# A change to a kernel

A Trainium2 kernel in raw Bass. Each change is traced through the code before it is run; then its result is given, and at the end why.

## The inputs

From the reference program:

~~~python
D_MODEL = 1024
BATCH = 1
SEQ = 512
DEPTH = 1
HEAD_DIM = 64
ATTN_GROUPS = ((128, 1), (512, 4), (2048, 16))
HEADS_PER_GROUP = 4
N_ATTN_HEADS = HEADS_PER_GROUP * len(ATTN_GROUPS)
ATTN_WIDTH = N_ATTN_HEADS * HEAD_DIM
ATTN_OUT_WIDTH = HEADS_PER_GROUP * HEAD_DIM
CONV_WIDTH = D_MODEL
CONV_K = 3
N_BUCKETS = 32
MAX_DISTANCE = 2048
N_EXPERTS = 32
TOP_K = 4
D_EXPERT = D_MODEL
SWIGLU_LIMIT = 7.0
SWIGLU_ALPHA = 1.702
MOE_BLOCK = 128
EPS = 1e-6
IN_SPLITS = (CONV_WIDTH, CONV_WIDTH, CONV_WIDTH, ATTN_WIDTH, ATTN_WIDTH, ATTN_WIDTH, D_MODEL, D_MODEL)
IN_WIDTH = sum(IN_SPLITS)
IN_CUTS = tuple(int(c) for c in np.cumsum(IN_SPLITS)[:-1])
kernel_name = "hybrid_gated_conv_dilated_attn_moe"
_drawn_inputs = setup_inputs
def setup_inputs(seed: int = 0) -> dict:
    key = jax.random.key(seed)
    ks = jax.random.split(key, 20)
    f32 = jnp.float32
    nrm = lambda k, shape, scale: jax.random.normal(k, shape, f32) * scale
    return {
        "x": nrm(ks[0], (BATCH, SEQ, D_MODEL), 1.0),
        "norm1_g": 1.0 + nrm(ks[1], (DEPTH, D_MODEL), 0.01),
        "w_in": nrm(ks[2], (DEPTH, D_MODEL, IN_WIDTH), D_MODEL ** -0.5),
        "q_norm_g": 1.0 + nrm(ks[3], (DEPTH, HEAD_DIM), 0.01),
        "k_norm_g": 1.0 + nrm(ks[4], (DEPTH, HEAD_DIM), 0.01),
        "rel_bias": nrm(ks[5], (N_BUCKETS, N_ATTN_HEADS), 0.1),
        "conv_w": nrm(ks[6], (DEPTH, CONV_K, CONV_WIDTH), CONV_K ** -0.5),
        "w_branch_conv": nrm(ks[7], (DEPTH, CONV_WIDTH, D_MODEL), CONV_WIDTH ** -0.5),
        "w_branch_attn": nrm(ks[8], (DEPTH, ATTN_OUT_WIDTH, D_MODEL), ATTN_OUT_WIDTH ** -0.5),
        "w_out": nrm(ks[9], (DEPTH, D_MODEL, D_MODEL), D_MODEL ** -0.5),
        "norm2_g": 1.0 + nrm(ks[10], (DEPTH, D_MODEL), 0.01),
        "w_router": nrm(ks[11], (DEPTH, D_MODEL, N_EXPERTS), D_MODEL ** -0.5),
        "b_router": nrm(ks[12], (DEPTH, N_EXPERTS), 0.01),
        "w_gate_up": nrm(ks[13], (DEPTH, N_EXPERTS, D_MODEL, 2 * D_EXPERT), D_MODEL ** -0.5),
        "b_gate_up": nrm(ks[14], (DEPTH, N_EXPERTS, 2 * D_EXPERT), 0.01),
        "w_down": nrm(ks[15], (DEPTH, N_EXPERTS, D_EXPERT, D_MODEL), D_EXPERT ** -0.5),
        "b_down": nrm(ks[16], (DEPTH, N_EXPERTS, D_MODEL), 0.01),
    }
def setup_inputs(seed=0):
    import zlib
    import numpy as np
    out = dict(_drawn_inputs(seed))
    spreads = {}
    factors = {'q_norm_g': 6.342, 'k_norm_g': 8.0, 'rel_bias': 2.986, 'b_gate_up': 8.0, 'b_down': 8.0}
    for name, (base, spread) in spreads.items():
        noise = np.random.default_rng([zlib.crc32(name.encode()), seed]).standard_normal(out[name].shape)
        drawn = base * np.exp(spread * noise) if base else spread * noise
        out[name] = __import__('jax').numpy.asarray(drawn.astype(out[name].dtype))
    for name, factor in factors.items():
        out[name] = (out[name] * factor).astype(out[name].dtype)
    return out
~~~

## The kernel

This version passes the check below. Parts that the changes do not touch are left out, as marked.

~~~python
import math
from contextlib import ExitStack
import numpy as np
import concourse.bass as bass
from concourse import mybir
F32 = mybir.dt.float32
F32R = mybir.dt.float32r
BF16 = mybir.dt.bfloat16
U32 = mybir.dt.uint32
ALU = mybir.AluOpType
ACT = mybir.ActivationFunctionType
AX = mybir.AxisListType
P = 128
D = 1024
S = 512
NB = S // P
KD = D // P
DH = 64
HPG = 4
NG = 3
NH = HPG * NG
QT = NH * DH // P
AW = NH * DH
# ... lines 24 to 32 left out
NSH = 2 * NB - 1
VEC = 2 * P
MAXOVER = S * TOPK // (P + 1)
# ... lines 36 to 38 left out
RAW = 3
# ... lines 40 to 44 left out
C_ID, C_TRI, C_BLK, C_ONE, C_IOTA = 0, 128, 256, 384, 512
# ... lines 46 to 49 left out
def constants():
# ... lines 51 to 54 left out
    c[:, C_BLK:C_BLK + P] = (p[:, None] // DH == p[None, :] // DH) / DH
# ... lines 56 to 62 left out
    c[:, C_SPARE] = S + p
# ... lines 64 to 86 left out
    for i in range(1, 4):
        order += [("gc", i), ("wbc", i)]
    order += [("ga", i) for i in range(4)]
    order += [("wo", i) for i in range(4)]
    return order
CHUNKS = weight_chunks()
NF = len(CHUNKS)
# ... lines 94 to 99 stand in the diff
    steps, unit = [], 0
    def units(n):
        nonlocal unit
        for _ in range(n):
            steps.append(("unit", unit))
            unit += 1
    for c in range(6):
        units(1)
        if c:
            steps.extend([("ss", 2 * c - 2), ("ss", 2 * c - 1)])
        units(1)
    units(1)
    steps.extend([("ss", 10), ("ss", 11)])
# ... lines 113 to 128 stand in the diff
def tile_events():
    ev = [("xT", k, k, "dve") for k in range(KD)]
    t = 0
    for kind, n in STEPS:
        if kind == "ss":
            ev.append(("ss", n, 4 + n % 4 if n < 10 else n % 2, "act"))
# ... lines 135 to 143 left out
        else:
            eng = {"cc": "act", "gc": "act", "ga": "act"}.get(name, "dve")
            ev += [(name, 2 * i + m, (t + m) % 4, eng) for m in range(2)]
            t += 2
    return ev
EVENTS = tile_events()
EV = {(kind, i): n for n, (kind, i, _, _) in enumerate(EVENTS)}
FREED = []
for _kind, _i, _bank, _eng in EVENTS:
    FREED.append((_eng, 1 + sum(e == _eng for e, _ in FREED)))
# ... lines 154 to 158 left out
for _n, _e in enumerate(EVENTS):
    BEFORE.append(max((m for m in range(_n) if EVENTS[m][2] == _e[2]), default=None))
def hybrid_block(nc, x, norm1_g, w_in, q_norm_g, k_norm_g, rel_bias, conv_w, w_branch_conv,
# ... lines 162 to 164 left out
    with ctx:
# ... lines 166 to 170 left out
        h2_dram = nc.dram_tensor("expert_inputs", (S, D), F32, kind="Internal").ap()
        slot_dram = nc.dram_tensor("slot_records", (P * NCOL, 2), U32, kind="Internal").ap()
        ps = ctx.enter_context(nc.psum_tensor("ps", [P, 8, 512], F32))
        cst = sb("cst", [P, C_END])
        small = sb("small", [P, 34 + KD])
        stat = sb("stat", [P, 32 + 4 * NB])
# ... lines 177 to 185 left out
        zT = sb("zT", [P, 2, KD, S], F32R)
        oT = sb("oT", [P, 2, 2, S], F32R)
        r1 = sb("r1", [P, 4 * D])
        r2 = sb("r2", [P, 6 * D])
        r3 = sb("r3", [P, 9 * 512])
        work = sb("work", [P, 4 * D])
        with nc.sbuf_tensor("hT", [P, 2, KD, S], F32R) as hT:
# ... lines 193 to 195 left out
        ident = cst[:, C_ID:C_ID + P]
        ones = cst[:, C_ONE:C_ONE + P]
        xin = r1[:, :].rearrange("p (b d) -> p b d", b=NB)
        v_sb = r1[:, 0:NB * AW].rearrange("p (b d) -> p b d", b=NB)
        t1 = r1[:, :].rearrange("p (k s) -> p k s", k=KD)
        h2 = xin
        xs = r1[:, 0:D]
        ysb = r1[:, D:2 * D]
        bdn = r1[:, 2 * D:3 * D]
        gT = r1[:, 3 * D:3 * D + P]
        qk = r2[:, :].rearrange("p (j s) -> p j s", j=2 * QT)
        ya = r2[:, 0:4 * D].rearrange("p (k s) -> p k s", k=KD)
        x2 = r2[:, 0:4 * D].rearrange("p (b d) -> p b d", b=NB)
        bk_sb = r2[0:BUCKETS + 1, 0:(NSH + 2) * VEC]
        vec_sb = r2[0:NH, (NSH + 2) * VEC:2 * (NSH + 2) * VEC]
        g2b = r2[:, 4 * D:5 * D]
        tail = r2[:, 4 * D:6 * D]
# ... lines 213 to 232 left out
        tb1 = r3[:, 0:HPG * NSH * P].rearrange("p (h n) -> p h n", h=HPG)
        tb23 = r3[:, HPG * NSH * P:].rearrange("p (h g n) -> p h g n", h=HPG, g=2)
        bpart = r3[0:3 * NE, 0:D].bitcast(BF16)
        braw = r3[0:3 * NE, D:3 * D]
        btmp = r3[0:3 * NE, 3 * D:4 * D].bitcast(BF16)
        lgT = r3[0:NE, D + MAXBLK * P // 2:D + MAXBLK * P // 2 + S]
# ... lines 239 to 246 stand in the diff
        act = work[:, 0:1024].rearrange("p (m n) -> p m n", m=2)
        g1b, u1b, sgb = work[:, 1024:1536], work[:, 1536:2048], work[:, 2048:2560]
        hot = work[:, 2560:3584].rearrange("p (e b n) -> p e b n", e=2, b=NB)
        byexp = work[:, 0:512].rearrange("p (b k e) -> p b k e", b=NB, k=TOPK)
        byoff = work[:, 512:1024].rearrange("p (b k e) -> p b k e", b=NB, k=TOPK)
        ov1 = work[:, 3072:3072 + MAXOVER * NE].rearrange("p (j e) -> p j e", e=NE)
        ov2 = work[:, 3584:3584 + MAXOVER * NE].rearrange("p (j e) -> p j e", e=NE)
        xTh, xTl = xT[:, 0:KD], xT[:, KD:2 * KD]
        aT = oT[:, :, :, :].rearrange("p a b (c n) -> p (a b c) n", n=P)
# ... lines 256 to 278 left out
        freed = {"act": sem("freed_act"), "dve": sem("freed_dve")}
        hi_ok = sem("hi_ok")
        squares_ok = sem("squares_ok")
        scores_pe, logits_ok, negmax_ok, exp_ok, recip_ok, probs_ok = [
            sem(n) for n in ("scores_pe", "logits_ok", "negmax_ok", "exp_ok", "recip_ok", "probs_ok")]
        probsT_pe, probsT_a, probsT_d = [sem(n) for n in ("probsT_pe", "probsT_a", "probsT_d")]
        values_pe, oT_hi, oT_lo = [sem(n) for n in ("values_pe", "oT_hi", "oT_lo")]
# ... lines 286 to 333 left out
        out_v = out[0:S].rearrange("(i b) d -> i b d", b=NB)
        h2_v = h2_dram.rearrange("(i b) d -> i b d", b=NB)
        def front_source(c):
            name, i = CHUNKS[c]
            cols = slice(256 * i, 256 * i + 256)
# ... lines 339 to 369 left out
        def toeplitz(head, g):
            v0 = 0 if g == 0 else NSH + g - 1
            nv = NSH if g == 0 else 1
            base = vec_dram[head:head + 1, VEC * v0:VEC * v0 + 1]
# ... lines 374 to 376 left out
        def _(sp):
# ... lines 378 to 387 left out
            for half in range(2):
                sp.dma_start(stage[32:33, DH * half:DH * half + DH], q_norm_g).then_inc(st_in, 16)
                sp.dma_start(stage[33:34, DH * half:DH * half + DH], k_norm_g).then_inc(st_in, 16)
            def load_front(c):
                if c >= RAW:
                    sp.wait_ge(split_lo, 2 * (c - RAW) + 2)
                dst = raw[:, c % RAW, :].rearrange("p (k n) -> p k n", k=2 if CHUNKS[c][0] == "wba" else KD)
                sp.dma_start(dst, front_source(c)).then_inc(rawin[c % RAW], 16)
# ... lines 396 to 398 left out
            sp.dma_start(vec_dram, vec_sb).then_inc(vec_out, 16)
            sp.wait_ge(vec_out, 16)
            for h in range(HPG):
                sp.dma_start(tb1[:, h, :].rearrange("p (v n) -> p v n", n=P), toeplitz(h, 0)).then_inc(tb_in, 16)
                for g in (1, 2):
                    sp.dma_start(tb23[:, h, g - 1:g, :], toeplitz(HPG * g + h, g)).then_inc(tb_in, 16)
# ... lines 405 to 411 stand in the diff
                    sp.wait_ge(merged_ok, KD)
                    for b in range(NB):
                        sp.dma_start(x2[:, b, :], x_v[:, b, :]).then_inc(x2_in, 16)
                    sp.dma_start(g2b, bass.AP(
                        norm2_g.tensor, norm2_g.offset, [[0, P], [1, D]])).then_inc(g2_in, 16)
                    sp.dma_start(wr_sb, w_router[0].rearrange("(k p) e -> p k e", p=P)).then_inc(wr_in, 16)
                    sp.dma_start(br_sb, bass.AP(b_router.tensor, b_router.offset, [[0, P], [1, NE]])).then_inc(wr_in, 16)
            def load_expert(g, c, e, first=False, what=None):
                dst, slot, _ = expert_raw(g, c)
# ... lines 421 to 423 left out
                if c < 8:
                    half, k0 = c // 4, 2 * (c % 4)
                    src = w_gate_up[0][bass.ds(e, 1)].rearrange("o (p k) (s n) -> p (o k s) n", p=P, s=2)[
                        :, 2 * k0:2 * k0 + 4, 512 * half:512 * half + 512]
                    dst = dst.rearrange("p (a n) -> p a n", a=4)
                else:
                    half, k0 = (c - 8) // 2, 2 * (c % 2)
                    src = w_down[0][bass.ds(e, 1)].rearrange("o (h p k) n -> p (o h) k n", h=2, p=P)[
                        :, half, k0:k0 + 2, :]
                    dst = dst.rearrange("p (k n) -> p k n", k=2)
                sp.dma_start(dst, src).then_inc(xraw_in[slot], 16)
# ... lines 435 to 465 left out
        def _(pe):
            def bank_free(ev):
                before = BEFORE[ev]
                if before is not None:
                    eng, n = FREED[before]
                    pe.wait_ge(freed[eng], n)
            def three(dst, a_hi, a_lo, b_hi, b_lo, start, stop):
                pe.matmul(dst, a_hi, b_hi, start=start, stop=False)
                pe.matmul(dst, a_hi, b_lo, start=False, stop=False)
                return pe.matmul(dst, a_lo, b_hi, start=False, stop=stop)
# ... lines 476 to 484 left out
            pe.transpose(ps[:, 7, 0:34 + KD], stage, ident[0:34 + KD, 0:34 + KD]).then_inc(pe_small, 1)
# ... lines 486 to 489 left out
            for k in range(KD):
                for b in range(NB):
                    last = pe.transpose(ps[:, k, P * b:P * b + P], xin[:, b, P * k:P * k + P], ident)
                last.then_inc(done, 1)
            def unit(n, tiles=(0, 1)):
                name, i = CHUNKS[n // 2]
                if 0 in tiles:
                    pe.wait_ge(split_lo, n + 1)
                wh, wl = w_hi[:, n % UN, :], w_lo[:, n % UN, :]
                h = n % 2
# ... lines 500 to 506 stand in the diff
                        c = slice(P * m, P * m + P)
                        for k in range(2):
                            last = three(ps[:, EVENTS[ev][2], :], wh[:, k, c], wl[:, k, c],
                                         oT[:, 0, k, :], oT[:, 1, k, :], k == 0, k == 1)
                    return last
                wh = wh.rearrange("p (k n) -> p k n", k=4)
                wl = wl.rearrange("p (k n) -> p k n", k=4)
                if name in ("v", "wo"):
                    src = hT if name == "v" else zT
                    for b in range(NB):
                        ev = EV[(name, 4 * i + b)]
                        if h == 0:
                            bank_free(ev)
                        for k in range(4):
# ... lines 521 to 523 left out
                            c = slice(P * b, P * b + P)
                            last = three(ps[:, EVENTS[ev][2], 0:256], src[:, 0, kk, c], src[:, 1, kk, c],
                                         wh[:, k, :], wl[:, k, :], kk == 0, kk == KD - 1)
                    return last
                src = zT if name == "wbc" else hT
                for m in tiles:
                    ev = EV[(name, 2 * i + m)]
                    if h == 0:
                        bank_free(ev)
                    for k in range(4):
                        kk = 4 * h + k
                        if m == 0:
                            pe.wait_ge(z_lo if name == "wbc" else freed["dve"], kk + 1)
                        c = slice(P * m, P * m + P)
                        last = three(ps[:, EVENTS[ev][2], :], wh[:, k, c], wl[:, k, c],
                                     src[:, 0, kk, :], src[:, 1, kk, :], kk == 0, kk == KD - 1)
                return last
            def square_sums(j):
                ev = EV[("ss", j)]
                bank_free(ev)
# ... lines 544 to 584 stand in the diff
                    unit(n, (1,) if ("half", n) in STEPS else (0, 1)).then_inc(used, 1)
                elif kind == "half":
                    unit(n, (0,))
                elif kind == "ss":
                    square_sums(n)
                elif kind == "S":
                    scores(n)
                elif kind == "T":
                    turn(n)
                elif kind == "PV":
                    values(n)
            pe.wait_ge(freed["dve"], FREED[EV[("wo", 4 * NB - 1)]][1])
            for k in range(KD):
                for b in range(NB):
                    last = pe.transpose(ps[:, k, P * b:P * b + P], x2[:, b, P * k:P * k + P], ident)
# ... lines 600 to 610 left out
            for b in range(NB):
                last = pe.transpose(ps[:, 1, NE * b:NE * b + NE], lgT[:, P * b:P * b + P], ident[0:NE, 0:NE])
# ... lines 613 to 634 left out
            pe.matmul(ps[:, 3, NE:2 * NE], nb_all, ident[0:NE, 0:NE], start=False, stop=True).then_inc(offsets_pe, 1)
            def turn_rows(half):
                for k in range(4):
                    last = pe.transpose(ps[:, bk_T + half, P * k:P * k + P],
                                        xs[:, 4 * half + k::KD], ident)
                last.then_inc(turned_pe, 1)
            def turn_act(half):
                for k in range(4):
                    last = pe.transpose(ps[:, bk_T + half, P * k:P * k + P], act[:, half, k::4], ident)
# ... lines 644 to 650 left out
            def gate_up(g, j):
                half, k = divmod(j, 8)
# ... lines 653 to 655 left out
                if k == 0:
                    for s in range(2):
                        pe.matmul(ps[:, base + s, :], sel[:, bass.ds(g, 1), :],
                                  bpart[:, D * s + 512 * half:D * s + 512 * half + 512],
# ... lines 660 to 684 left out
            for j in range(16):
                gate_up(0, j)
                if j == 3:
                    pe.wait_ge(gates_ok, 1)
                    pe.transpose(ps[:, bk_D, 0:P], gmat.rearrange("p b e -> p (b e)"), ident).then_inc(gT_pe, 1)
# ... lines 690 to 729 left out
        def _(sc):
            def split(n):
# ... lines 732 to 734 left out
                nc.scalar.activation(packed(w_hi, n), raw_unit(n, (n // 2) % RAW), ACT.Copy).then_inc(split_hi, 1)
            sc.wait_ge(eps_ok, 1)
            nc.scalar.activation(stat[:, 30:31], stat[:, 31:32], ACT.Sqrt)
            for b in range(NB):
# ... lines 739 to 741 left out
                nc.scalar.activation(work[:, 0:D] if b % 2 == 0 else work[:, D:2 * D], xin[:, b, :], ACT.Square,
                                     accum_out=stat[:, b:b + 1]).then_inc(ssq, 1)
            sc.wait_ge(ssq, NB)
            nc.scalar.activation(stat[:, 4:8], stat[:, 0:4], ACT.Sqrt, scale=1.0 / D,
                                 bias=stat[:, 31:32]).then_inc(rstd_s, 1)
            for j in range(5):
                w = min(512, (NSH + 2) * VEC - 512 * j)
                sc.wait_ge(pe_vec, j + 1)
                nc.scalar.activation(vec_sb[:, 512 * j:512 * j + w], ps[0:NH, j, 0:w], ACT.Copy).then_inc(vec_rd, 1)
# ... lines 751 to 753 left out
            for k in range(KD):
                sc.wait_ge(done, DONE[("xT", k)])
                nc.scalar.activation(hT[:, 0, k, :], ps[:, k, :], ACT.Copy, scale=small[:, k:k + 1]).then_inc(hi_ok, 1)
            for kind, n in STEPS:
                if kind == "unit":
                    if n + AHEAD < UF:
                        split(n + AHEAD)
                    name, i = CHUNKS[n // 2]
                    if name == "wba":
                        for m in range(4):
# ... lines 764 to 770 stand in the diff
                        continue
                    if name == "wo" and i == 3:
                        nc.scalar.activation(stat[:, 30:31], stat[:, 31:32], ACT.Sqrt)
                    if name == "wo":
                        for b in range(NB):
                            if i == 0 and b == 0:
                                sc.wait_ge(merged_lo, KD)
                            sc.wait_ge(freed["dve"], FREED[EV[("wo", NB * i + b)]][1])
                            if i or b:
                                sc.wait_ge(ssq, NB + NB * i + b)
                            nc.scalar.activation(work[:, 0:256], x2[:, b, 256 * i:256 * i + 256], ACT.Square,
                                                 accum_out=stat[:, 32 + NB * b + i:33 + NB * b + i]).then_inc(ssq, 1)
                        continue
                    for m in range(2):
                        t = 2 * i + m
                        if name in ("q", "k"):
                            j = t + (QT if name == "k" else 0)
                            ev = EV[(name, t)]
# ... lines 789 to 793 left out
                        if name == "cc":
                            ev = EV[(name, t)]
                            sc.wait_ge(used, n + 1)
                            if t == 0:
                                sc.wait_ge(freed["dve"], FREED[EV[("k", QT - 1)]][1])
                            if t >= 2:
                                sc.wait_ge(conv_ok, t - 1)
                            nc.scalar.activation(cu[:, m, :], ps[:, EVENTS[ev][2], :],
                                                 ACT.Copy).then_inc(freed["act"], 1)
                        if name == "cb":
                            sc.wait_ge(freed["dve"], FREED[EV[(name, t)]][1])
                            nc.scalar.activation(zT[:, 0, t, :], yv[:, m, :], ACT.Copy).then_inc(z_hi, 1)
                        if name in ("gc", "ga"):
                            ev = EV[(name, t)]
# ... lines 808 to 810 left out
                            elif name == "gc":
                                sc.wait_ge(freed["dve"], FREED[EV[("wbc", t - 2)]][1])
                            elif t < 2:
                                sc.wait_ge(freed["dve"], FREED[EV[("wbc", KD - 1)]][1])
                            else:
                                sc.wait_ge(merged_lo, t - 1)
                            nc.scalar.activation(cu[:, m, :], ps[:, EVENTS[ev][2], :],
                                                 ACT.Sigmoid).then_inc(freed["act"], 1)
                        if name == "ga":
                            sc.wait_ge(merged_ok, t + 1)
                            nc.scalar.activation(zT[:, 0, t, :], cu[:, m, :], ACT.Copy).then_inc(merged_hi, 1)
                elif kind == "ss":
                    ev = EV[("ss", n)]
                    sc.wait_ge(done, DONE[("ss", n)])
                    if n >= 2:
                        j = n - 2
                        sc.wait_ge(freed["dve"], FREED[EV[("q", j) if j < QT else ("k", j - QT)]][1])
                    nc.scalar.activation(cu[:, n % 2, :], ps[:, EVENTS[ev][2], :], ACT.Sqrt,
# ... lines 829 to 846 stand in the diff
                sc.wait_ge(xraw_in[slot], 16 * nth)
                sc.wait_ge(used, unit_base(g) + (2 * c - XUN + 2))
                nc.scalar.activation(expert_pair(0, c), chunk, ACT.Copy).then_inc(split_hi, 2)
            sc.wait_ge(sum_ok, 1)
            nc.scalar.activation(stat[:, 16:20], stat[:, 12:16], ACT.Sqrt, scale=1.0 / D,
                                 bias=stat[:, 31:32]).then_inc(rstd_s, 1)
            for k in range(0, KD, 2):
                sc.wait_ge(h2T_pe, k + 1)
                nc.scalar.activation(h2T[:, k, :], ps[:, k, :], ACT.Copy,
                                     scale=small[:, 34 + k:35 + k]).then_inc(h2T_a, 1)
# ... lines 857 to 860 left out
            nc.scalar.activation(lgT, ps[0:NE, 0, :], ACT.Copy).then_inc(logitsT_ok, 1)
            sc.wait_ge(top4_ok, 1)
            nc.scalar.activation(gate, gate, ACT.Exp).then_inc(gate_exp_ok, 1)
            for c in range(3, XUN // 2):
                split_expert(0, c)
            for half in range(2):
                sc.wait_ge(turned_pe, 2 + half)
                nc.scalar.activation(xTh[:, 4 * half:4 * half + 4, :],
                                     ps[:, bk_T + half, :].rearrange("p (k n) -> p k n", n=P),
                                     ACT.Copy).then_inc(turned_hi, 1)
            sc.wait_ge(blocks_ok, 2)
            nblk = sc.value_load(ublk[0:1, NCOL:NCOL + 1], min_val=NE, max_val=MAXBLK)
            def turned(g, which, dst, bank):
                sc.wait_ge(turned_pe, tile(g, which))
                nc.scalar.activation(dst, ps[:, bank, :].rearrange("p (k n) -> p k n", n=P),
                                     ACT.Copy).then_inc(turned_hi, 1)
            def sigmoid(g, half):
                sc.wait_ge(used, unit_base(g) + (8 * half + 8))
                nc.scalar.activation(g1b, ps[:, bk_A + 2 * half, :], ACT.Relu, scale=-1.0,
                                     bias=stat[:, 24:25]).then_inc(gate_clamped, 1)
                sc.wait_ge(gate_clamped, 2 * g + half + 1)
                sc.wait_ge(act_ok, 2 * g + half + 1)
                nc.scalar.activation(sgb, g1b, ACT.Sigmoid, scale=-ALPHA,
                                     bias=stat[:, 25:26]).then_inc(sigmoid_ok, 1)
            def store_y(g, units, stored):
# ... lines 886 to 888 left out
                for s in range(2):
                    nc.scalar.activation(ysb[:, 512 * s:512 * s + 512], ps[:, bk_D + s, :],
                                         ACT.Copy, scale=uix[:, 2:3].bitcast(F32)).then_inc(y_ok, 1)
# ... lines 892 to 923 left out
        def _(ve):
            links = [0]
            def link(ins):
                links[0] += 1
                ins.then_inc(chain, 1)
                ve.wait_ge(chain, links[0])
# ... lines 930 to 935 left out
            nc.vector.memset(stat[:, 31:32], EPS).then_inc(eps_ok, 1)
# ... lines 937 to 945 left out
            nc.vector.tensor_scalar(small[:, 32:33], small[:, 32:33], DH ** -0.5, None, ALU.mult).then_inc(small_rd, 1)
            ve.wait_ge(rstd_s, 1)
            link(nc.vector.reciprocal(stat[:, 4:8], stat[:, 4:8]))
            for b in range(NB):
                nc.vector.tensor_scalar(xin[:, b, :], xin[:, b, :], stat[:, 4 + b:5 + b], None,
                                        ALU.mult).then_inc(xn_ok, 1)
# ... lines 952 to 954 left out
            for k in range(KD):
                ve.wait_ge(hi_ok, k + 1)
                nc.vector.scalar_tensor_tensor(hT[:, 1, k, :], ps[:, k, :], small[:, k:k + 1],
                                               hT[:, 0, k, :].bitcast(F32), ALU.mult,
                                               ALU.subtract).then_inc(freed["dve"], 1)
            def convolve(m, t):
                u, y = cu[:, m, :], yv[:, m, :]
                tap = [small[:, 8 + KD * i + t:9 + KD * i + t] for i in range(3)]
                link(nc.vector.tensor_scalar(y, u, tap[2], None, ALU.mult))
                def add(dst, src, w):
                    link(nc.vector.scalar_tensor_tensor(dst, src, w, dst, ALU.mult, ALU.add))
                add(y[:, P:S], u[:, 0:S - P], tap[1])
                add(y[:, 1:P], u[:, S - P:S - 1], tap[1])
                add(y[:, 2 * P:S], u[:, 0:S - 2 * P], tap[0])
                y2, u2 = [a.rearrange("p (b n) -> p b n", b=NB) for a in (y, u)]
                nc.vector.scalar_tensor_tensor(y2[:, 0:2, 1:P], u2[:, 2:4, 0:P - 1], tap[0], y2[:, 0:2, 1:P],
                                               ALU.mult, ALU.add).then_inc(conv_ok, 1)
            for kind, n in STEPS:
                if kind == "unit":
# ... lines 974 to 980 left out
                    if name in ("v", "wo"):
                        for b in range(NB):
                            ev = EV[(name, NB * i + b)]
                            ve.wait_ge(used, n + 1)
                            src = ps[:, EVENTS[ev][2], 0:256]
                            if name == "v":
                                nc.vector.tensor_copy(v_sb[:, b, 256 * i:256 * i + 256], src).then_inc(freed["dve"], 1)
                            else:
                                dst = x2[:, b, 256 * i:256 * i + 256]
# ... lines 990 to 992 left out
                                nc.vector.tensor_tensor(dst, src, dst, ALU.add).then_inc(freed["dve"], 1)
                        continue
                    for m in range(2):
                        t = 2 * i + m
                        if name == "cx":
                            ev = EV[(name, t)]
                            ve.wait_ge(freed["act"], FREED[EV[("cc", t)]][1])
                            ve.wait_ge(used, n + 1)
                            nc.vector.tensor_tensor(cu[:, m, :], cu[:, m, :], ps[:, EVENTS[ev][2], :],
                                                    ALU.mult).then_inc(freed["dve"], 1)
                        if name == "cx" and m == 1:
                            ve.wait_ge(freed["dve"], FREED[ev][1])
# ... lines 1005 to 1007 left out
                        if name == "cb":
                            ev = EV[(name, t)]
                            ve.wait_ge(used, n + 1)
                            ve.wait_ge(conv_ok, t + 1)
                            nc.vector.tensor_tensor(yv[:, m, :], yv[:, m, :], ps[:, EVENTS[ev][2], :],
                                                    ALU.mult).then_inc(freed["dve"], 1)
                            ve.wait_ge(z_hi, t + 1)
                            nc.vector.tensor_tensor(zT[:, 1, t, :], yv[:, m, :], zT[:, 0, t, :].bitcast(F32),
                                                    ALU.subtract).then_inc(z_lo, 1)
                        if name == "wbc":
                            ev = EV[(name, t)]
# ... lines 1019 to 1025 stand in the diff
                            ve.wait_ge(freed["act"], FREED[EV[("ga", t)]][1])
                            link(nc.vector.tensor_tensor(cu[:, m, :], cu[:, m, :], ya[:, t, :], ALU.mult))
                            nc.vector.tensor_tensor(cu[:, m, :], cu[:, m, :], t1[:, t, :], ALU.add).then_inc(merged_ok, 1)
                            ve.wait_ge(merged_hi, t + 1)
                            nc.vector.tensor_tensor(zT[:, 1, t, :], cu[:, m, :], zT[:, 0, t, :].bitcast(F32),
                                                    ALU.subtract).then_inc(merged_lo, 1)
                elif kind == "ss":
                    j = n
                    proj = EV[("q", j) if j < QT else ("k", j - QT)]
                    ve.wait_ge(freed["act"], FREED[EV[("ss", j)]][1])
                    link(nc.vector.reciprocal(cu[:, j % 2, :], cu[:, j % 2, :]))
                    if j == 0:
                        ve.wait_ge(vec_out, 16)
                    g = small[:, 32:33] if j < QT else small[:, 33:34]
                    dst, a, b = [t.rearrange("p (b n) -> p b n", b=NB) for t in (
                        qk[:, j, :], ps[:, EVENTS[proj][2], :], cu[:, j % 2, :])]
                    if j < QT:
# ... lines 1043 to 1072 stand in the diff
                ve.wait_ge(split_hi, unit_base(g) + (2 * c + 2))
                nc.vector.tensor_tensor(expert_pair(1, c), chunk, expert_pair(0, c).bitcast(F32),
                                        ALU.subtract).then_inc(split_lo, 2)
            ve.wait_ge(ssq, NB + 4 * NB)
            nc.vector.tensor_reduce(stat[:, 12:16], stat[:, 32:32 + 4 * NB].rearrange("p (b i) -> p b i", b=NB),
                                    AX.X, ALU.add).then_inc(sum_ok, 1)
            def half_turned(k):
                ve.wait_ge(h2T_pe, k + 1)
                nc.vector.tensor_scalar(h2T[:, k, :], ps[:, k, :], small[:, 34 + k:35 + k], None,
                                        ALU.mult).then_inc(h2T_d, 1)
            half_turned(1)
            ve.wait_ge(rstd_s, 2)
            nc.vector.reciprocal(stat[:, 16:20], stat[:, 16:20]).then_inc(rstd2_ok, 1)
# ... lines 1086 to 1089 left out
            for b in range(NB):
                nc.vector.scalar_tensor_tensor(h2[:, b, :], x2[:, b, :], stat[:, 16 + b:17 + b], g2b,
                                               ALU.mult, ALU.mult).then_inc(h2_ok, 1)
            split_expert(0, 0)
            ve.wait_ge(logit_rows_pe, 1)
            for b in range(NB):
                last = nc.vector.scalar_tensor_tensor(lgt[:, b, :], ps[:, 1, NE * b:NE * b + NE],
                                                      stat[:, 16 + b:17 + b], br_sb, ALU.mult, ALU.add)
# ... lines 1098 to 1101 left out
            link(nc.vector.tensor_scalar(idxf[:, :, 0:TOPK], idx8[:, :, 0:TOPK], 1.0, None, ALU.add))
# ... lines 1103 to 1109 left out
            nc.vector.tensor_reduce(msk, ohk.rearrange("p b k e -> p b e k"), AX.X, ALU.add).then_inc(chosen_ok, 1)
            ve.wait_ge(ranks_pe, 1)
            ve.wait_ge(chosen_ok, 1)
            link(nc.vector.scalar_tensor_tensor(sg1, ps[:, 1, 0:P].rearrange("p (b e) -> p b e", b=NB), 1.0, msk,
                                                ALU.add, ALU.mult))
            def gates():
                ve.wait_ge(gate_exp_ok, 1)
                link(nc.vector.tensor_reduce(stat[:, 20:24], gate, AX.X, ALU.add))
                link(nc.vector.reciprocal(stat[:, 20:24], stat[:, 20:24]))
                link(nc.vector.tensor_tensor(gate, gate, stat[:, 20:24].unsqueeze(2).to_broadcast([P, NB, TOPK]),
                                             ALU.mult))
                nc.vector.tensor_copy(rec[:, :, 1].bitcast(F32).rearrange("p (b k) -> p b k", b=NB),
                                      gate).then_inc(records_ok, 1)
            def gates_by_expert():
                for b in range(NB):
                    last = nc.vector.tensor_tensor(ohk[:, b], ohk[:, b],
                                                   gate[:, b, :].unsqueeze(2).to_broadcast([P, TOPK, NE]), ALU.mult)
                link(last)
                nc.vector.tensor_reduce(gmat, ohk.rearrange("p b k e -> p b e k"), AX.X, ALU.add).then_inc(gates_ok, 1)
            def place_records():
                for b in range(NB):
                    last = nc.vector.tensor_tensor(byoff[:, b], ohk[:, b],
                                                   off32.unsqueeze(1).to_broadcast([P, TOPK, NE]), ALU.mult)
                link(last)
                link(nc.vector.tensor_reduce(o16, byoff.rearrange("p b k e -> p (b k) e"), AX.X, ALU.add))
# ... lines 1135 to 1140 left out
                link(nc.vector.scalar_tensor_tensor(o16, o16, float(NE + 1), q16[:, 0, :], ALU.add, ALU.mult))
                link(nc.vector.tensor_tensor(o16v, o16v, e16, ALU.add))
                link(nc.vector.tensor_tensor(q16[:, 1, :], q16[:, 1, :], q16[:, 2, :], ALU.add))
                link(nc.vector.tensor_tensor(o16, o16, q16[:, 1, :], ALU.add))
                link(nc.vector.tensor_tensor(q16[:, 1, :], q16[:, 1, :], q16[:, 0, :], ALU.add))
                link(nc.vector.scalar_tensor_tensor(r16, q16[:, 1, :], -float(P), r16, ALU.mult, ALU.add))
                link(nc.vector.scalar_tensor_tensor(o16, r16, float(NCOL), o16, ALU.mult, ALU.add))
                nc.vector.tensor_scalar(record_at[:, :], o16, -float(NCOL + 1), None, ALU.add).then_inc(places_ok, 1)
# ... lines 1149 to 1157 left out
            nc.vector.tensor_tensor(nbk[:, 3:4], nbk[:, 0:1], nbk[:, 2:3], ALU.add).then_inc(blocks_ok, 1)
            ve.wait_ge(turned_pe, 1)
            ve.wait_ge(ix_set, 1)
            nc.vector.tensor_scalar(uix[:, 0:4:3], ps[:, bk_T, 0:2], float(OUT_OF_RANGE), None,
                                    ALU.add).then_inc(turned_read, 1)
# ... lines 1163 to 1173 left out
            nc.vector.tensor_scalar(ublk[:, NCOL:NCOL + 1], ps[:, 3, 2 * NE - 1:2 * NE], float(NE), None,
                                    ALU.add).then_inc(blocks_ok, 1)
            for half in range(2):
                ve.wait_ge(turned_hi, half + 1)
                dst = xTl[:, 4 * half:4 * half + 4, :]
# ... lines 1179 to 1191 left out
            def activate(g, half):
                ve.wait_ge(sigmoid_ok, 2 * g + (half + 1))
                nc.vector.scalar_tensor_tensor(sgb, ps[:, bk_A + 2 * half, :], LIMIT, sgb, ALU.min,
                                               ALU.mult).then_inc(gate_up_ok, 1)
# ... lines 1196 to 1198 left out
                nc.vector.scalar_tensor_tensor(act[:, half, :], u1b, 1.0, sgb, ALU.add,
                                               ALU.mult).then_inc(act_ok, 1)
# ... lines 1201 to 1205 left out
            def add_down_bias(n):
                ve.wait_ge(down_bias_pe, n + 1)
                cols = slice(512 * n, 512 * n + 512)
                nc.vector.tensor_tensor(x2[:, :, cols], x2[:, :, cols], ps[:, bk_D:bk_D + NB, :],
                                        ALU.add).then_inc(x2_biased, 1)
# ... lines 1211 to 1252 left out
        def _(gp):
            links = [0]
            def link(ins):
                links[0] += 1
                ins.then_inc(pchain, 1)
                gp.wait_ge(pchain, links[0])
# ... lines 1259 to 1275 left out
            last_token = gp.to_reg(S - 1)
# ... lines 1277 to 1299 left out
            over = slice(NE, MAXBLK)
            def total(dst, src):
                w = NE
                while w > 2:
                    w //= 2
                    link(nc.gpsimd.tensor_tensor(src[:, :, 0:w], src[:, :, 0:w], src[:, :, w:2 * w], ALU.add))
                link(nc.gpsimd.tensor_tensor(dst, src[:, :, 0], src[:, :, 1], ALU.add))
            def over_experts():
# ... lines 1308 to 1311 left out
                link(nc.gpsimd.tensor_tensor(ov1, ov1, ov2, ALU.mult))
                link(nc.gpsimd.tensor_tensor(ov2, ov1, erow, ALU.mult))
# ... lines 1314 to 1316 left out
            def over_selectors():
                link(nc.gpsimd.tensor_scalar(sel[:, over, :], eb[0:3 * NE, over].unsqueeze(2).to_broadcast(
                    [3 * NE, MAXOVER, P]), cst[0:3 * NE, C_RMOD:C_RMOD + 1], None, ALU.is_equal))
                link(nc.gpsimd.tensor_scalar(eb, eb, 1.0, -1.0, ALU.max, ALU.add))
# ... lines 1321 to 1325 left out
            def gather_next(g):
                gp.wait_ge(turned_pe, tile(g, BEGIN))
                nc.gpsimd.tensor_copy(uix[:, 0:1], slots[:, bass.ds(g + 3, 1), 0]).then_inc(column_ok, 1)
                gp.wait_ge(column_ok, g)
                gp.sem_inc(gp_step, 1)
                gather()
            def scatter(g, earlier, outputs):
# ... lines 1333 to 1335 left out
                gp.wait_ge(y_ok, outputs)
                gp.wait_ge(row_column_ok, g)
                gp.sem_inc(gp_step, 1)
                nc.gpsimd.indirect_dma_start(
                    out=out, out_offset=bass.IndirectOffsetOnAxis(ap=uix[:, 1:2], axis=0),
                    in_=ysb, in_offset=None, compute_op=ALU.add).then_inc(y_out, 16)
            def stored(blocks):
# ... lines 1343 to 1354 stand in the diff
                g = before + 1
                scatter(g, 2 * before, 2 * before + 2)
                gather_next(g)
                stored(before)
            scatter(nblk, 2 * but_one, 2 * nblk)
            stored(but_one)
# ... lines 1361 to 1364 left out
def kernel(**inputs):
# ... lines 1366 to 1372 left out
    for name, a in given.items():
        arrays[f"in_{name}"] = a
        args.append(nc.dram_tensor(f"in_{name}", a.shape, mybir.dt.from_np(a.dtype), kind="ExternalInput").ap())
    args.append(nc.dram_tensor("out", (S + P, D), F32, kind="ExternalOutput").ap())
    hybrid_block(nc, *args)
    r = run_bass_kernel_spmd(nc, [arrays], core_ids=[0])
    return r.results[0]["out"][0:S].reshape(1, S, D)
~~~

## The check

Each version is built for the chip and then run in the instruction-level simulator with its race detector on. The run must end, and the outputs must be finite and agree with the reference within bounds. A version can fail by a data race, a semaphore race, a deadlock, NaN or inf, wrong values, a read of memory that it has not written, or a refusal by the build. The simulator fills memory that was never written with NaN and refuses most reads of bytes that still belong to an earlier tile. The race detector takes semaphore waits and drains, with what follows from them, as order. Queue order serves between TensorE's matmuls and transposes, except in the row-tile case below; on another engine it does not order a compute instruction's write after an earlier compute instruction's read, whatever the distance. It also counts as data races, when nothing orders them, two engines on one PSUM bank and 32-partition quadrant, reads included; two matmuls from different row tiles of one tiling mode into one bank and quadrant; and two Pool instructions in which different Q7 cores both read or both write the same 16 partitions, the cores being counted from each operand's start partition. A wait on an engine's compute instruction covers its earlier compute instructions. Most reads of SBUF or PSUM bytes last written under another tensor's name are refused, padding included.

## Change 1, to the kernel above

~~~diff
--- before.py
+++ after.py
@@ -94,6 +94,7 @@
 UF = 2 * NF
 CPE = 12
 UPE = 2 * CPE
+PAIRS = HPG // 2 * NB
 IN_COL = {"cb": 0, "cc": D, "cx": 2 * D, "q": 3 * D, "k": 3 * D + AW, "v": 3 * D + 2 * AW,
           "gc": 3 * D + 3 * AW, "ga": 4 * D + 3 * AW}
 def front_steps():
@@ -113,16 +114,9 @@
     units(5)
     halves = [(kind, n) for n in range(unit, unit + 24) for kind in ("half", "unit")]
     unit += 24
-    steps.extend([halves[0], ("S", 0), ("M", 0)])
-    for u in range(HPG * NB):
-        steps.extend(halves[3 * u + (u == 0):3 * u + 2])
-        if u + 1 < HPG * NB:
-            steps.append(("S", u + 1))
-        steps.append(("T", u))
-        if u + 1 < HPG * NB:
-            steps.append(("M", u + 1))
-        steps.append(halves[3 * u + 2])
-        steps.append(("PV", u))
+    for n in range(PAIRS):
+        steps.extend([("S", n), ("M", n)] + halves[6 * n:6 * n + 3] + [("T", n)])
+        steps.extend(halves[6 * n + 3:6 * n + 5] + [("PV", n), halves[6 * n + 5]])
     units(UF - unit)
     return steps
 STEPS = front_steps()
@@ -239,8 +233,9 @@
         sel = r3[0:3 * NE, D:D + MAXBLK * P // 2].bitcast(BF16).rearrange("p (g n) -> p g n", n=P)
         cu = work[:, 0:1024].rearrange("p (m s) -> p m s", m=2)
         yv = work[:, 1024:2048].rearrange("p (m s) -> p m s", m=2)
-        prob = work[:, 2048:2816]
-        pT = work[:, 2816:3584]
+        prob = work[:, 2048:3584].rearrange("p (e n) -> p e n", e=2)
+        pT = r1[:, 3 * D:4 * D].rearrange("p (e n) -> p e n", e=2)
+        pT23 = work[:, 3584:4096].rearrange("p (e n) -> p e n", e=2)
         relm = work[0:BUCKETS + 1, 3584:3584 + NH]
         stage = work[0:34 + KD, 3600:3728]
         h2T = work[:, :].rearrange("p (k s) -> p k s", k=KD)
@@ -405,7 +400,7 @@
             for c in range(RAW, NF):
                 load_front(c)
                 if CHUNKS[c] == ("gc", 1):
-                    sp.wait_ge(logits_ok, HPG * NB)
+                    sp.wait_ge(logits_ok, PAIRS)
                     for part in range(3):
                         sp.dma_start(braw[NE * part:NE * part + NE, :], b_gate_up[0]).then_inc(bias_in, 16)
                 if CHUNKS[c] == ("wo", 3):
@@ -500,7 +495,7 @@
                 if name == "wba":
                     wh = wh.rearrange("p (k n) -> p k n", k=2)
                     wl = wl.rearrange("p (k n) -> p k n", k=2)
-                    pe.wait_ge(oT_lo, HPG * NB)
+                    pe.wait_ge(oT_lo, PAIRS)
                     for m in range(4):
                         ev = EV[("wba", 4 * h + m)]
                         bank_free(ev)
@@ -544,41 +539,44 @@
                 pe.wait_ge(squares_ok, j + 1)
                 pe.matmul(ps[:, EVENTS[ev][2], :], cst[:, C_BLK:C_BLK + P], yv[:, j % 2, :],
                           start=True, stop=True).then_inc(done, 1)
-            def scores(u):
-                hh, b = divmod(u, NB)
-                half = slice(DH * (hh % 2), DH * (hh % 2) + DH)
-                if u == 0:
+            def scores(n):
+                pair, b = divmod(n, NB)
+                if n == 0:
                     pe.wait_ge(freed["dve"], FREED[EV[("k", QT - 1)]][1])
                     for bb in range(NB):
-                        eng, n = FREED[EV[("v", 2 * NB + bb)]]
-                        pe.wait_ge(freed[eng], n)
+                        eng, m = FREED[EV[("v", 2 * NB + bb)]]
+                        pe.wait_ge(freed[eng], m)
                 else:
-                    pe.wait_ge(logits_ok, u)
+                    pe.wait_ge(logits_ok, n)
                 for g in range(NG):
-                    j = 2 * g + hh // 2
+                    j = 2 * g + pair
                     keys = slice(0, S) if g == 0 else slice(P * b, P * b + P)
-                    dst = ps[:, 4, :] if g == 0 else ps[:, 5, P * (g - 1):P * g]
-                    last = pe.matmul(dst, qk[half, j, P * b:P * b + P], qk[half, QT + j, keys],
-                                     start=True, stop=True)
+                    for e in range(2):
+                        half = slice(DH * e, DH * e + DH)
+                        dst = ps[:, 4 + e, :] if g == 0 else ps[:, 6 + e, P * (g - 1):P * g]
+                        last = pe.matmul(dst, qk[half, j, P * b:P * b + P], qk[half, QT + j, keys],
+                                         start=True, stop=True)
                 last.then_inc(scores_pe, 1)
-            def turn(u):
-                pe.wait_ge(probs_ok, u + 1)
-                if u:
-                    pe.wait_ge(oT_lo, u)
+            def turn(n):
+                pe.wait_ge(probs_ok, 2 * n + 2)
+                if n:
+                    pe.wait_ge(oT_lo, n)
                 for c in range(6):
-                    last = pe.transpose(ps[:, 6 + c // 4, P * (c % 4):P * (c % 4) + P],
-                                        prob[:, P * c:P * c + P], ident)
+                    for e in range(2):
+                        dst = ps[:, 4 + e, P * c:P * c + P] if c < 4 else ps[:, 6 + e, P * (c - 4):P * (c - 3)]
+                        last = pe.transpose(dst, prob[:, e, P * c:P * c + P], ident)
                 last.then_inc(probsT_pe, 1)
-            def values(u):
-                hh, b = divmod(u, NB)
-                pe.wait_ge(probsT_a, u + 1)
-                pe.wait_ge(probsT_d, u + 1)
-                dst = ps[DH * (hh % 2):DH * (hh % 2) + DH, 7, 256:256 + P]
+            def values(n):
+                pair, b = divmod(n, NB)
+                pe.wait_ge(probsT_a, n + 1)
+                pe.wait_ge(probsT_d, n + 1)
                 for c in range(6):
-                    g = 0 if c < 4 else c - 3
-                    head = HPG * g + hh
-                    last = pe.matmul(dst, v_sb[:, c if c < 4 else b, DH * head:DH * head + DH],
-                                     pT[:, P * c:P * c + P], start=(c == 0), stop=(c == 5))
+                    for e in range(2):
+                        head = HPG * (0 if c < 4 else c - 3) + 2 * pair + e
+                        src = pT[:, e, P * c:P * c + P] if c < 4 else pT23[:, e, P * (c - 4):P * (c - 3)]
+                        last = pe.matmul(ps[DH * e:DH * e + DH, 7, 256:256 + P],
+                                         v_sb[:, c if c < 4 else b, DH * head:DH * head + DH], src,
+                                         start=(c == 0), stop=(c == 5))
                 last.then_inc(values_pe, 1)
             for kind, n in STEPS:
                 if kind == "unit":
@@ -764,7 +762,7 @@
                             ev = EV[("wba", 4 * (n % 2) + m)]
                             sc.wait_ge(used, n + 1)
                             if n % 2 == 0 and m == 0:
-                                sc.wait_ge(scores_pe, HPG * NB)
+                                sc.wait_ge(scores_pe, PAIRS)
                             nc.scalar.activation(ya[:, 4 * (n % 2) + m, :], ps[:, EVENTS[ev][2], :],
                                                  ACT.Copy).then_inc(freed["act"], 1)
                     if n % 2 == 0:
@@ -829,18 +827,20 @@
                                          bias=stat[:, 31:32]).then_inc(freed["act"], 1)
                 elif kind == "M":
                     sc.wait_ge(negmax_ok, n + 1)
-                    nc.scalar.activation(prob, prob, ACT.Exp, bias=stat[:, 8:9],
-                                         accum_out=stat[:, 9:10]).then_inc(exp_ok, 1)
+                    for e in range(2):
+                        nc.scalar.activation(prob[:, e, :], prob[:, e, :], ACT.Exp, bias=stat[:, 8 + e:9 + e],
+                                             accum_out=stat[:, 12 + e:13 + e]).then_inc(exp_ok, 1)
                     sc.wait_ge(recip_ok, n + 1)
-                    nc.scalar.activation(prob, prob, ACT.Copy, scale=stat[:, 11:12]).then_inc(probs_ok, 1)
+                    for e in range(2):
+                        nc.scalar.activation(prob[:, e, :], prob[:, e, :], ACT.Copy,
+                                             scale=stat[:, 14 + e:15 + e]).then_inc(probs_ok, 1)
                 elif kind == "T":
                     sc.wait_ge(probsT_pe, n + 1)
-                    nc.scalar.activation(pT[:, 0:512], ps[:, 6, :], ACT.Copy).then_inc(probsT_a, 1)
+                    nc.scalar.activation(pT, ps[:, 4:6, :], ACT.Copy).then_inc(probsT_a, 1)
                 elif kind == "PV":
-                    hh, b = divmod(n, NB)
-                    half = slice(DH * (hh % 2), DH * (hh % 2) + DH)
+                    pair, b = divmod(n, NB)
                     sc.wait_ge(values_pe, n + 1)
-                    nc.scalar.activation(oT[half, 0, hh // 2, P * b:P * b + P][:, ::-1], ps[half, 7, 256:256 + P],
+                    nc.scalar.activation(oT[:, 0, pair, P * b:P * b + P][:, ::-1], ps[:, 7, 256:256 + P],
                                          ACT.Copy).then_inc(oT_hi, 1)
             def split_expert(g, c):
                 chunk, slot, nth = expert_raw(g, c)
@@ -1019,7 +1019,7 @@
                             ve.wait_ge(used, n + 1)
                             ve.wait_ge(freed["act"], FREED[EV[("gc", t)]][1])
                             if t == 0:
-                                ve.wait_ge(values_pe, HPG * NB)
+                                ve.wait_ge(values_pe, PAIRS)
                             nc.vector.tensor_tensor(t1[:, t, :], cu[:, m, :], ps[:, EVENTS[ev][2], :],
                                                     ALU.mult).then_inc(freed["dve"], 1)
                         if name == "ga":
@@ -1043,30 +1043,30 @@
                         dst = dst[:, :, ::-1]
                     nc.vector.scalar_tensor_tensor(dst, a, g, b, ALU.mult, ALU.mult).then_inc(freed["dve"], 1)
                 elif kind == "M":
-                    hh, b = divmod(n, NB)
+                    pair, b = divmod(n, NB)
+                    heads = slice(2 * pair, 2 * pair + 2)
                     if n == 0:
                         ve.wait_ge(tb_in, 16 * NH)
                     else:
                         ve.wait_ge(probsT_pe, n)
                     ve.wait_ge(scores_pe, n + 1)
                     lo = P * (NB - 1 - b)
-                    nc.vector.tensor_tensor(prob[:, 0:512], ps[:, 4, :], tb1[:, hh, lo:lo + 512], ALU.add)
-                    link(nc.vector.tensor_tensor(prob[:, 512:768], ps[:, 5, 0:256],
-                                                 tb23[:, hh].rearrange("p g n -> p (g n)"), ALU.add))
-                    nc.vector.tensor_reduce(stat[:, 10:11], prob, AX.X, ALU.max).then_inc(logits_ok, 1)
+                    nc.vector.tensor_tensor(prob[:, :, 0:512], ps[:, 4:6, :], tb1[:, heads, lo:lo + 512], ALU.add)
+                    link(nc.vector.tensor_tensor(prob[:, :, 512:768], ps[:, 6:8, 0:256],
+                                                 tb23[:, heads].rearrange("p h g n -> p h (g n)"), ALU.add))
+                    nc.vector.tensor_reduce(stat[:, 10:12], prob, AX.X, ALU.max).then_inc(logits_ok, 1)
                     ve.wait_ge(logits_ok, n + 1)
-                    nc.vector.tensor_scalar(stat[:, 8:9], stat[:, 10:11], -1.0, None, ALU.mult).then_inc(negmax_ok, 1)
-                    ve.wait_ge(exp_ok, n + 1)
-                    nc.vector.reciprocal(stat[:, 11:12], stat[:, 9:10]).then_inc(recip_ok, 1)
+                    nc.vector.tensor_scalar(stat[:, 8:10], stat[:, 10:12], -1.0, None, ALU.mult).then_inc(negmax_ok, 1)
+                    ve.wait_ge(exp_ok, 2 * n + 2)
+                    nc.vector.reciprocal(stat[:, 14:16], stat[:, 12:14]).then_inc(recip_ok, 1)
                 elif kind == "T":
                     ve.wait_ge(probsT_pe, n + 1)
-                    nc.vector.tensor_copy(pT[:, 512:768], ps[:, 7, 0:256]).then_inc(probsT_d, 1)
+                    nc.vector.tensor_copy(pT23, ps[:, 6:8, 0:256]).then_inc(probsT_d, 1)
                 elif kind == "PV":
-                    hh, b = divmod(n, NB)
-                    half = slice(DH * (hh % 2), DH * (hh % 2) + DH)
+                    pair, b = divmod(n, NB)
                     ve.wait_ge(oT_hi, n + 1)
-                    hi, lo = [oT[half, i, hh // 2, P * b:P * b + P][:, ::-1] for i in range(2)]
-                    nc.vector.tensor_tensor(lo, ps[half, 7, 256:256 + P], hi.bitcast(F32),
+                    hi, lo = [oT[:, i, pair, P * b:P * b + P][:, ::-1] for i in range(2)]
+                    nc.vector.tensor_tensor(lo, ps[:, 7, 256:256 + P], hi.bitcast(F32),
                                             ALU.subtract).then_inc(oT_lo, 1)
             def split_expert(g, c):
                 chunk, _, _ = expert_raw(g, c)
@@ -1343,12 +1343,12 @@
                 gp.wait_ge(y_out, 16 * blocks)
                 gp.sem_inc(rows_free, 1)
             gp.wait_ge(slots_in, 16)
+            gather_next(1)
             over_experts()
             gp.wait_ge(x2_biased, 2)
             for b in range(NB):
                 gp.dma_start(out_v[:, b, :], x2[:, b, :]).then_inc(out_set, 16)
             gp.dma_start(out[S:S + P, :], x2[:, 0, :]).then_inc(out_set, 16)
-            gather_next(1)
             over_selectors()
             gp.wait_ge(out_set, 16 * (NB + 1))
             with gp.Fori(1, but_one) as before:
~~~

### Trace

1. Hunks, in order.
- `PAIRS = HPG // 2 * NB` = 8.
- `front_steps`: 8 rounds, each `S, M, 3 halves, T, 2 halves, PV, 1 half`, in place of 16.
- Buffers: `prob` = `work` 2048:3584 as [2,768]; `pT` = `r1` 3072:4096; `pT23` = `work` 3584:4096.
- SP: `logits_ok` target 8. PE `wba`: `oT_lo` target 8.
- PE `scores` (banks 4-7), `turn` (banks 4-7), `values` (bank 7, columns 256:384).
- ACT: `scores_pe` target 8; M, T, PV per pair, `stat` 8:10 and 12:16.
- DVE: `values_pe` target 8; M, T, PV per pair.
- Pool: `gather_next(1)` moves ahead of `over_experts()`.

2. Step counts. The 24 units make 48 halves; n=0 uses halves 0-5 and n=7 uses 42-47, so none is lost or repeated. Units before them: 12 (q, k), then 1+5 complete the 18 of q, k and v. The first filler is unit 18. Round 0 is half18, unit18, half19, then T0, unit19, half20, then PV0, unit20, then S1. The counts agree.

3. Do the new buffer places clash? `v_sb` holds 4·768 = 3072 columns, so `pT` starts just after it. The earlier user of `r1` 3072:4096 is `xin` b=3, read last by the transposes whose `done` ACT has waited for. The later user is `t1` k=6,7, written after `values_pe` reaches 8. `pT23` overlays `relm` and `stage`, both PE operands from the start of the kernel; DVE writes it after `probsT_pe` 1, and a PE wait covers earlier PE instructions. `prob` occupies exactly the old range of `prob` and `pT`. Placement closes.

4. M at n=0, 3, 7. The DVE adds read `ps[:, 4:6, :]` as [P,2,512] and `ps[:, 6:8, 0:256]` as [P,2,256]; `tb1[:, heads, lo:lo+512]` with lo = 384, 0, 0 ends within 896. Each add has one PSUM input, which is legal. The second add is linked, then the reduction gives [P,2] into `stat` 10:12. `exp_ok` gets two increments per round, and DVE waits for 2, 8, 16; `recip_ok` waits are 1, 4, 8; `probs_ok` is 2, 8, 16 and `turn` waits for the same. The in-place Copy follows Exp through `recip_ok`. Is `stat` 14:16 rewritten too early? DVE has passed `probsT_pe` n, which follows the previous Copies through `probs_ok`. `stat` 12:14 is rewritten by ACT after `recip_ok` of the previous round. M is ordered.

5. Row and column tiles. In `scores`, e=0 reads partitions 0:64 and writes banks 4 and 6; e=1 reads 64:128 and writes banks 5 and 7. Different row tiles do not share a bank. In `values`, e picks output partitions 0:64 or 64:128 of bank 7; the accumulation groups are in different quadrants, and the Trainium skill's page "PSUM — Partial Sum Buffer" states that `first_mm` clears only the quadrants written. These close.

6. `turn(n)` writes banks 4-7 after `probs_ok` 2n+2, hence after DVE read the scores, and after `oT_lo` n. `values(n)` waits `probsT_a` and `probsT_d` n+1, so the transposed data in banks 4-7 has been read before bank 7 receives the products. Both are ordered.

7. The question for `scores(n)`, n≥1: which reads of banks 4-7 are still open when it writes? Its wait is
`pe.wait_ge(logits_ok, n)`.
That is the DVE reduction of M(n-1), long before T(n-1) and PV(n-1). Reads of the transposes are closed by the `values(n-1)` waits ahead on PE. What remains is the read of the products of `values(n-1)`: ACT reads `ps[:, 7, 256:256 + P]` and increments `oT_hi`; DVE reads the same columns and increments `oT_lo`. S(n) writes `ps[:, 6 + e, P * (g - 1):P * g]`, which for e=1 is bank 7, columns 0:256, all four quadrants.
The removed code put scores in banks 4 and 5 only, and its next writer of bank 7 was `turn`, behind `oT_lo`. Bank 7 now gets its next writer earlier, at S.

8. Could another PE wait between PV0 and S1 supply the order? Between them stands only unit20 with tiles `(1,)`. `if 0 in tiles: pe.wait_ge(split_lo, n + 1)` is skipped; `if m == 0` skips the `freed["dve"]` wait. unit20 has h=0, so `bank_free` runs for tile 1 of chunk 10. Projection banks rotate over four, chunk 9 takes two of them and chunk 10 the other two, so the preceding event on that bank is a v event, freed before S0: `scores(0)` already waits for the final v events. No wait on `oT_hi` or `oT_lo` stands on PE until `turn(1)`, after S1. The value `logits_ok` ≥ 1 was met in round 0. The disjoint columns do not help: the same PSUM page says two engines in one bank and quadrant collide whatever the address.
At n=2 the filler is unit23 with h=1, so no `bank_free` at all. At n=7 it is unit38 with h=0; its predecessor event belongs to an earlier chunk whose consumer precedes PV6 in the ACT and DVE step order, so it does not cover PV6's reads either.

9. S1's e=1 matmuls can thus run while ACT or DVE reads bank 7 for PV0: `values(0)` finishes, ACT begins its read on `values_pe` 1, and DVE begins only after `oT_hi` 1, while PE needs only half a unit's matmuls before S1. Whatever the timing, no chain of waits links these reads to the write.

10. Remaining places. PV on ACT and DVE covers 128 partitions; `oT[:, i, pair, ...]` keeps head 2·pair+e in half e, as before. T on ACT reads two banks into [P,2,512], matching shapes. The targets of 8 match one increment per round. `gather_next(1)` waits `turned_pe` for tile(1, BEGIN); whether it depends on `over_experts` lies in lines left out. That code runs long after the front part.

11. Forecast: the printed waits leave the PE write of S(n) to bank 7 unordered with the ACT and DVE reads of PV(n-1), from S1 on and on every schedule. It comes well before the moved gather. The expected failure is a data race on a PSUM bank.

Verdict before the run: it fails with a data race (chance of passing: 4 in 100).

### Result

The version failed with a data race.

~~~text
PsumBankConflict: PSUM bank conflict (core 0): PE WRITE(ps) and the earlier Activation READ(ps) both use PSUM bank 7, partitions 0-31, and nothing orders them: the earlier instruction is Activation instruction #74 and engine PE is only synchronized with Activation instructions through #70.
Prior Instruction I-4272 : ACT Activation wait:S[values_pe]>=1 out=[dt.float32r@oT_set+127:[[2048, 128], [-1, 128]]] in=[dt.float32@ps_set+3840:[[4096, 128], [1, 128]], 0, 1, 0] func=ActivationFunctionType.Copy  update:S[oT_hi]++1
Current Instruction I-1380 :  PE Matmult out=[dt.float32@ps_set+3584:[[4096, 128], [1, 128]]] in=[dt.float32@r2_set+397440:[[6144, 64], [1, 128]], dt.float32@r2_set+394368:[[6144, 64], [1, 128]]] start_tensor_calc=True stop_tensor_calc=True tile_size=(64, 128) tile_position=(64, 0) 
~~~

## Trying a fix

Step 7 found it: the PE write is the S(1) matmul at tile_position (64, 0) into bank 7, and the Activation read is PV(0), columns 256:384. `scores` has to wait for `oT_lo` n, which follows `oT_hi` n and also the reduction counted by `logits_ok`.

~~~diff
--- before.py
+++ after.py
@@ -548,5 +548,5 @@
                         pe.wait_ge(freed[eng], m)
                 else:
-                    pe.wait_ge(logits_ok, n)
+                    pe.wait_ge(oT_lo, n)
                 for g in range(NG):
                     j = 2 * g + pair
~~~

`oT_lo` n is raised by the DVE read of bank 7, itself behind `oT_hi` n, so both reads precede S(n). PV(n-1) stands before S(n) in `STEPS`, so no waiting cycle appears. The DVE queue also covers M(n-1). The main remaining risk is the moved `gather_next(1)`, whose `turned_pe` wait might need `over_experts` through lines left out, and so deadlock. Chance of passing: 77 in 100.

The patched version passed the check.

The run confirms that `oT_lo` n orders the reads of `PV` before `scores(n)` writes bank 7, and the feared deadlock at the moved `gather_next(1)` did not appear; the patched version was not run on a chip. The patch cures the fault. It also orders more than bank 7 needs: the matmuls into banks 4 to 6 now wait as well. The same wait in `turn` is left redundant.

## Why change 1 failed

The deciding rule is the message's and that of the Trainium skill's page "PSUM — Partial Sum Buffer": two engines may not use one bank and quadrant unordered, whatever the columns. Before the change, `turn` was the next writer there, already behind its own wait. The page reports wrong reads and error 1004 when such accesses overlap, so a chip would be at risk too, whenever the timing lets them meet (not run).

The trace in hindsight. Step 7 decided it, by listing the reads still open when `scores(n)` writes its banks; step 8 then ruled out the other PE waits between PV0 and S1. Both hold. The DVE read that the trace also named has the same gap, but the message does not name it. The v-event predecessor in step 8 rests on left-out lines of `tile_events` and the chunk order; the message agrees with the finding that nothing there covers PV0. The doubt about the moved `gather_next(1)` in step 10 is settled for the check only: the patched version keeps that order and passes.

To carry over. When a change spreads a matmul's outputs over more PSUM banks, list for each bank and 32-partition quadrant every other engine's read or write still open at the new, earlier write, at any column, and find the wait ahead of that write, since one placed later in the same engine's stream does not cover it.
